# A change to a kernel

A Trainium2 kernel in Tile. Each change is traced through the code before it is run; then its result is given, and at the end why.

## The inputs

From the reference program:

~~~python
D_MODEL = 1024
BATCH = 1
SEQ = 1024
DEPTH = 1
DEC_BATCH = 8
DEC_SEQ = 8
PAST_LEN = 512
PAGE_SIZE = 128
HEAD_DIM = 64
D_MIX = D_MODEL
H_NSA = (D_MIX // 2) // HEAD_DIM
H_FOX = (D_MIX // 2) // HEAD_DIM
G_NSA = 2
R_NSA = H_NSA // G_NSA
CMP_LEN = 32
CMP_STRIDE = 16
CMP_HID = 2 * HEAD_DIM
SEL_BLOCK = 64
SEL_TOP = 16
WINDOW = 512
Q_BLOCK = 128
ROPE_THETA = 10000.0
EPS = 1e-6
NEG = -1e30
FORCED = 1e4
SIZES = [H_NSA * HEAD_DIM] + [G_NSA * HEAD_DIM] * 6 + [3 * H_NSA, H_NSA * HEAD_DIM] + [H_FOX * HEAD_DIM] * 3 + [H_FOX, H_FOX * HEAD_DIM]
SPLIT_POINTS = tuple(int(v) for v in np.cumsum(SIZES)[:-1])
N_IN = int(sum(SIZES))
kernel_name = 'nsa_fox_hymba_decode_step'
~~~

## The kernel

This version passes the check below. Parts that the changes do not touch are left out, as marked.

~~~python
import math
from contextlib import ExitStack
import numpy as np
import concourse.bass as bass
import concourse.tile as tile
from concourse import mybir
from concourse.bass import ds
from concourse._compat import with_exitstack
F32 = mybir.dt.float32
F32R = mybir.dt.float32r
F16 = mybir.dt.float16
BF16 = mybir.dt.bfloat16
# ... lines 13 to 16 left out
PSUM = bass.MemoryType.PSUM
D = 1024
NT = 8
# ... lines 20 to 23 left out
NEG = -1e30
SHIFT = 5.5
TINY = 1e-30
def shape_constants():
    c = {}
    ident = np.eye(128, dtype=np.float32)
    tri = (np.arange(128)[:, None] <= np.arange(128)[None, :]).astype(np.float32)
    c["c_ident"] = ident
    c["c_tri"] = np.concatenate([tri, np.ones((128, 384), np.float32)], 1)
    dm = np.where(np.arange(128)[None, :] > np.arange(128)[:, None], NEG, 0).astype(np.float32)
    fm = np.where(np.arange(128)[None, :] < np.arange(128)[:, None], NEG, 0).astype(np.float32)
    c["c_mask"] = np.concatenate([dm, fm], 1)
    q = np.arange(T).reshape(NT, 128)
    st = np.where(np.arange(63)[None, None, :] * 16 + 31 <= q[:, :, None], 0, NEG).astype(np.float32)
    half = np.concatenate([st.reshape(T, 63).T, np.full((1, T), NEG, np.float32)], 0)
    c["c_stairt"] = np.concatenate([half, half], 0)
    st[:, :, 0] = 0
    st = np.concatenate([st, np.full((NT, 128, 1), NEG, np.float32)], 2)
    c["c_stair"] = np.ascontiguousarray(st.transpose(1, 0, 2))
# ... lines 43 to 70 left out
    c["c_rope"] = cs
    return c
def bc(ap, shape):
    return ap.to_broadcast(shape)
@with_exitstack
def layer_kernel(ctx, tc, a, o):
    nc = tc.nc
    P = ctx.enter_context(tc.tile_pool(name="const", bufs=1))
    SX = ctx.enter_context(ExitStack())
    SC = ctx.enter_context(ExitStack())
# ... lines 81 to 83 left out
    ident = P.tile([128, 128], F32, name="ident")
    ones = P.tile([128, 128], F32, name="ones")
# ... lines 86 to 88 left out
    nc.vector.memset(nhalf, -0.5)
    va16 = P.tile([128, NT, 4, 130], F16, name="va16")
    gate = P.tile([128, 9, 8, 3], F32, name="gate")
    fbx = P.tile([128, 9, 8], F32, name="fbx")
    logf = P.tile([128, 9, 8], F32, name="logf")
    gains = P.tile([128, 6, 64], F32, name="gains")
    bfb = P.tile([128, 8], F32, name="bfb")
    maskb = P.tile([128, 256], BF16, name="maskb")
    maskw = P.tile([128, 512], BF16, name="maskw")
    PJ = P
    identb = P.tile([128, 128], BF16, name="identb")
    vsc = P.tile([128, 4, 2], F32, name="vsc")
    zs = P.tile([128, 4], F32, name="zs")
    qs = P.tile([64, 2, 8, 64], F32, name="qs")
    nc.vector.memset(va16[:, :, :, 64:65], 1.0)
    ck_p = P.tile([63, 2, 64], F32, name="ck_p")
    cv_p = P.tile([63, 2, 65], F32, name="cv_p")
    nc.gpsimd.memset(cv_p[:, :, 64:65], 1.0)
    nc.vector.memset(fbx, 0.0)
    nc.vector.memset(gate, 0.0)
    X = SX.enter_context(tc.tile_pool(name="xt", bufs=1, side="right", reuse_waits="tile"))
    C = SC.enter_context(tc.tile_pool(name="cmp", bufs=1, reuse_waits="tile"))
    W = SX.enter_context(tc.tile_pool(name="w", bufs=2, side="right", reuse_waits="tile"))
    B = S1.enter_context(tc.tile_pool(name="work", bufs=2, side="right", reuse_waits="tile"))
    PS = S1.enter_context(tc.tile_pool(name="ps", bufs=1, space=PSUM))
    rope = B.tile([128, 9, 2, 32], F32, name="rope", bufs=1)
# ... lines 115 to 136 stand in the diff
        nc.gpsimd.tensor_tensor(st[:n, 0:1], st[:n, 1:2], nhalf[:n, 0:1], op=ALU.pow)
        nc.vector.scalar_tensor_tensor(sq[:n], x[:n], st[:n, 0:1], gb[:n], op0=ALU.mult, op1=ALU.mult)
        for h in range(2):
            p = PS.tile([128, 4, 128], F32, name="tr", bufs=2)
            for i in range(4):
                kt = 4 * h + i
                nc.tensor.transpose(p[:, i, :n], sq[:n, kt * 128:(kt + 1) * 128], ident[:n, :n])
            if t < NT:
                hi, lo = (z[:, 4 * h:4 * h + 4, t * 128:(t + 1) * 128] for z in (xth, xtl))
            else:
                hi, lo = (xts[:, 4 * h:4 * h + 4, z * 64:(z + 1) * 64] for z in (0, 1))
            nc.scalar.activation(hi, p[:, :, :n], AF.Copy)
            nc.vector.tensor_sub(lo, p[:, :, :n], hi)
    bank = {"tr": ("ctr", 1), "acc": ("acc", 4, 288), "ws": 2}
    w_in = a["w_in"][0].rearrange("(kt p) n -> p kt n", p=128)
    def load_w(cols, vcols=None, vi=None, split=None):
        n = sum(c1 - c0 for c0, c1 in cols)
        sv = W.tile([128, 24], F32, name="vst", bufs=3)
        un = W.tile([128, 4], F32, name="un", bufs=3)
        parts, st = [], []
        v0 = vcols.start if vcols is not None and vcols.start else n
        spans = [(slice(0, n), 0)] if vcols is None else [(vcols, 4)] + ([(slice(0, v0), 0)] if v0 < n else []) + (
            [(slice(vcols.stop, n), 8)] if vcols.stop < n else [])
        used = max(x for _, x in spans) + 4
        if vcols is not None and v0 == n:
            nc.gpsimd.memset(sv[:, 0:4], 0.0)
        for q in range(4):
# ... lines 164 to 168 left out
            sq = W.tile([128, 2, 288], F16, name="vsq", bufs=1)
            for c, x in spans:
                nc.scalar.activation(sq[:, :, c], s[:, :, c], AF.Square, accum_out=sv[:, x + q:x + q + 1])
            st.append(s)
        p = PS.tile([128, 12], F32, name="tr", bufs=bank["ws"])
        nc.tensor.matmul(p[:, 0:used], ones, sv[:, 0:used], start=True, stop=True)
# ... lines 175 to 179 left out
        for q in range(4):
            w = W.tile([128, 2, 2, 288], F16, name="wsp", bufs=8)
            hi, lo = (w[:, z, :, :n] for z in (0, 1))
            s = st[q][:, :, :n]
            if q % 2 if split is None else split:
# ... lines 185 to 195 left out
        if vcols is not None:
# ... lines 197 to 207 left out
    def project(w, n, t):
        ps = PS.tile([128, bank["acc"][2]], F32, name=bank["acc"][0], bufs=bank["acc"][1])
        if t < NT:
            for k in range(KT):
                for j, (x, i) in enumerate(((xth, 0), (xth, 1), (xtl, 0))):
# ... lines 213 to 216 left out
        lo = B.tile([64, 288], F32, name="slo", bufs=1)
        nc.scalar.activation(lo[:, :n], ps[64:128, :n], AF.Copy)
        s = B.tile([64, 288], F32, name="ssum", bufs=1)
# ... lines 220 to 223 left out
    def rms_scale(src, n, h, un):
        sq = B.tile([128, 4, 64], F32, name="nsq")
        ss = B.tile([128, 2, 4], F32, name="nss")
        nc.scalar.activation(sq[:n, :h], src, AF.Square)
        nc.vector.tensor_reduce(out=ss[:n, 0, :h], in_=sq[:n, :h], axis=AX.X, op=ALU.add)
# ... lines 229 to 231 left out
    def rotate(src, n, h, tab, t, dst):
        u = B.tile([128, 4, 64], F32, name="ropea")
        v = B.tile([128, 4, 64], F32, name="ropeb")
# ... lines 235 to 239 left out
    def norm_rotate(src, n, h, tab, t, dst, un):
        r = rms_scale(src, n, h, un)
        x = B.tile([128, 4, 64], F32, name="nx", bufs=1)
# ... lines 243 to 249 left out
    def rope_table(k, un):
        if k is None:
            r = B.tile([128, 9, 2, 64], F32, name="rt", bufs=1)
            for j in range(2):
                nc.gpsimd.tensor_scalar(r[:, :, 0, j * 32:(j + 1) * 32], rope[:, :, 0, :], un[:, 0:1], None, op0=ALU.mult)
            nc.vector.tensor_scalar(r[:, :, 1, 0:32], rope[:, :, 1, :], un[:, 0:1], -1.0, op0=ALU.mult, op1=ALU.mult)
            nc.gpsimd.tensor_scalar(r[:, :, 1, 32:64], rope[:, :, 1, :], un[:, 0:1], None, op0=ALU.mult)
            return r
        r = B.tile([128, 9, 2, 64], F32, name="rt", bufs=1)
        g1 = bc(gains[:, k, None, 0:32], [128, 9, 32])
        g2 = bc(gains[:, k, None, 32:64], [128, 9, 32])
        nc.vector.tensor_tensor(r[:, :, 0, 0:32], rope[:, :, 0, :], g1, op=ALU.mult)
        nc.vector.tensor_tensor(r[:, :, 0, 32:64], rope[:, :, 0, :], g2, op=ALU.mult)
        nc.vector.scalar_tensor_tensor(r[:, :, 1, 0:32], rope[:, :, 1, :], -1.0, g2, op0=ALU.mult, op1=ALU.mult)
        nc.vector.tensor_tensor(r[:, :, 1, 32:64], rope[:, :, 1, :], g1, op=ALU.mult)
# ... lines 265 to 280 left out
    def kv_tile(n):
        x = B.tile([128, 4, 64], F32, name="kv", bufs=3)
        return x
    def flat(ap):
        return ap.rearrange("p h d -> p (h d)")
    def do_cmp(ps, n, t, tab, un):
# ... lines 287 to 290 left out
        store("cmp", t, flat(kv[:n]), n)
    def do_kv(ps, n, t, tab, kind, i, un):
# ... lines 293 to 297 left out
        if t < NT:
            split_v(s[:, 2:4], va16[:, t, 2 * i:2 * i + 2], un)
            if kind == "slc":
                store("slc", t, flat(kv), n)
            elif t >= 4:
                nc.sync.dma_start(p_win[(t - 4) * 128:(t - 3) * 128], flat(kv))
            else:
                nc.sync.dma_start(kpark[t], flat(kd))
        elif kind == "slc":
            store("slc", t, flat(kv[:n]), n)
        else:
            nc.sync.dma_start(wpark, flat(kv[:n]))
            for b in range(NB):
                nc.sync.dma_start(s_win[b, 504:512], flat(kv[b * 8:b * 8 + 8]))
# ... lines 312 to 314 left out
    def do_qa(ps, n, t, tab, c, un):
        s = heads(ps[:n, 0:256], 4)
        if t < NT:
            q = kv_tile(n)
            norm_rotate(s, n, 4, tab, t, q[:], un)
            nc.sync.dma_start(qpark[t, :, 256 * c:256 * c + 256], flat(q))
        else:
            norm_rotate(s, n, 4, tab, t, qs[:, 0].rearrange("p (r g) d -> p g r d", g=2)[:, c], un)
    def do_kb(ps, n, t, c, un):
        dst = kv_tile(n)[:n]
        norm_gain(heads(ps[:n, 0:256], 4), n, 4, 4, dst, un)
        store("fox", t, flat(dst), n, 256 * c)
# ... lines 327 to 331 left out
    def do_vb(ps, n, t, c, un):
# ... lines 333 to 335 left out
        if t < NT:
            split_v(s, vb16[:, t, 4 * c:4 * c + 4], un)
        store("fox", t, flat(kv[:n]), n, 512 + 256 * c)
# ... lines 339 to 346 left out
    def do_z(ps, n, t, c, un):
# ... lines 348 to 350 left out
        th = B.tile([128, 256], F32, name="zt", tag="ropea")
        z = B.tile([128, 256], F32, name="z", tag="ropeb")
# ... lines 353 to 355 left out
    ptab = P.tile([1, 32], I32, name="ptab")
    page_regs = {}
    def page(b, j):
        if (b, j) not in page_regs:
            page_regs[b, j] = nc.sync.value_load(ptab[0:1, 4 * b + j:4 * b + j + 1], min_val=0,
                                                 max_val=a["cache_fox_kv"].shape[1] - 1)
        return page_regs[b, j]
    c_s = [C.tile([31, NB, 2, 64], F32, name=f"c_s{kv}") for kv in range(2)]
    cmp_pages = a["cache_nsa_cmp_kv"][0].rearrange("n (m p) s g d -> n m p (s g) d", p=2)
    cmp_prompt = o["p_cmp"][0, 0].rearrange("(a m p) s g d -> a m p (s g) d", a=4, p=2)
    cw2 = C.tile([128, 2, 64], F32, name="cw2")
    cbias = C.tile([128, 2, 2], F32, name="cbias")
    cw = []
    def cmp_weights():
        cw.append(C.tile([128, 2, 16, 128], F32, name="cw", tag="vb16"))
# ... lines 371 to 377 left out
    def cmp_hidden(acc, kv, n, dst):
        t = C.tile([128, 130], F32, name="hth", bufs=1)
        u = C.tile([128, 130], F32, name="hb", bufs=1)
# ... lines 381 to 383 left out
    def cmp_norm(src, n, h, dst):
        sq = C.tile([64, 4, 64], F32, name="csq", tag="ksp", bufs=1)
        ss = C.tile([64, 2, 4], F32, name="css")
        nc.scalar.activation(sq[:n, :h], src, AF.Square)
        nc.vector.tensor_reduce(out=ss[:n, 0, :h], in_=sq[:n, :h], axis=AX.X, op=ALU.add)
        nc.gpsimd.tensor_scalar(ss[:n, 1, :h], ss[:n, 0, :h], 1.0 / 64, EPS, op0=ALU.mult, op1=ALU.add)
        nc.gpsimd.tensor_tensor(ss[:n, 0, :h], ss[:n, 1, :h], nhalf[:n, :h], op=ALU.pow)
        for k in range(h):
            nc.vector.scalar_tensor_tensor(dst[:, k], src[:, k], ss[:n, 0, k:k + 1], gains[:n, 5, :],
                                           op0=ALU.mult, op1=ALU.mult)
    def cmp_pairs(loads, dst):
        st = []
        for load in loads:
            x = C.tile([128, 4, 2, 64], F32, name="cpair", bufs=4)
            load(x)
            st.append(x)
        for kv in range(2):
            p = PS.tile([128, 2, 2, 128], F32, name="ctr", bufs=1)
            for j in range(2):
                for g in range(2):
                    nc.tensor.transpose(p[:, j, g], st[j][:, 2 * kv + g].rearrange("m p d -> m (p d)"), ident)
            for g in range(2):
                nc.scalar.activation(dst(kv, g), p[:, :, g].rearrange("p j (c r) -> p r j c", r=8), AF.Copy)
    def cmp_acc(kv, n, view):
        acc = PS.tile([128, 256], F32, name="sa", bufs=1)
        for i in range(16):
            h, r = divmod(i, 8)
            nc.tensor.matmul(acc[:, 0:n], cw[0][:, kv, i], view(h, r), start=(i == 0), stop=(i == 15))
# ... lines 412 to 418 stand in the diff
            nc.sync.dma_start(pet[16 * kv:16 * kv + 16], (a["pe_cmp_k"], a["pe_cmp_v"])[kv][0].rearrange("(s p) d -> s (p d)", p=2))
        p = PS.tile([128, 2, 2, 128], F32, name="ctr", bufs=1)
        nc.tensor.transpose(p[:, 0, 0, 0:32], pet, ident[0:32, 0:32])
        for kv in range(2):
            nc.scalar.activation(cx[kv][:, :, 132:134],
                                 p[:, 0, 0, 16 * kv:16 * kv + 16].rearrange("p (h r) -> p r h", h=2), AF.Copy)
        def load(k):
            def f(x):
                for p in range(2):
                    nc.sync.dma_start(x[:, :, p], cmp_prompt[k, :, p])
            return f
        for q in range(2):
            cmp_pairs([load(2 * q), load(2 * q + 1)],
                      lambda kv, g: cx[kv][:, :, g * 66 + 32 * q:g * 66 + 32 * q + 32].rearrange("p r (j c) -> p r j c", j=2))
        for kv in range(2):
            acc = cmp_acc(kv, 133, lambda h, r: cx[kv][:, r, h:h + 133])
            nc.scalar.activation(cbias[:, kv, 0:1], acc[:, 132:133], AF.Copy)
            nc.scalar.activation(cbias[:, kv, 1:2], acc[:, 132:133], AF.Copy, scale=0.5)
            hs = C.tile([128, 130], F32, name="chs", tag="qsp", bufs=1)
            cmp_hidden(acc[:, 0:130], kv, 130, hs)
            p = PS.tile([128, 2, 2, 128], F32, name="ctr", bufs=1)
            pv_ = p[0:63, 0].rearrange("p a b -> p (a b)")[:, 0:128].rearrange("p (g d) -> p g d", g=2)
            for g in range(2):
                nc.tensor.matmul(pv_[:, g], hs[:, g * 66:g * 66 + 63], cw2[:, kv], start=True, stop=True)
            if kv == 0:
                cmp_norm(pv_, 63, 2, ck_p)
            else:
                nc.scalar.activation(cv_p[:, :, 0:64], pv_, AF.Copy)
    def cmp_cached(q):
        cy = [C.tile([128, 8, 4, 34], F32, name=f"cy{kv}", tag=f"cy{kv}") for kv in range(2)]
# ... lines 449 to 460 left out
        for kv in range(2):
            acc = cmp_acc(kv, 128, lambda h, r: cy[kv][:, r, :, h:h + 32])
            hs = C.tile([128, 130], F32, name="chs", tag="qsp", bufs=1)
            cmp_hidden(acc[:, 0:128], kv, 128, hs[:, 0:128])
            p = PS.tile([128, 2, 2, 128], F32, name="ctr", bufs=1)
# ... lines 466 to 476 left out
    def sample_compressed():
        qbn = C.tile([128, NB, 64], F32, name="qbn", tag="cpair", bufs=4)
        nc.gpsimd.memset(qbn, 0.0)
        p = PS.tile([128, 512], F32, name="ctr", bufs=1)
        pq = p[:, 0:256].rearrange("p (r b t) -> p r b t", r=4, b=8)
        for r in range(4):
            nc.tensor.transpose(p[:, r * 64:(r + 1) * 64], flat(qs[:, 0, 2 * r:2 * r + 2]), ident[0:64, 0:64])
# ... lines 484 to 487 left out
        kct = C.tile([128, NB, 32], F32, name="kct", tag="cpair", bufs=4)
        p = PS.tile([128, 512], F32, name="ctr", bufs=1)
        for b in range(NB):
            nc.tensor.transpose(p[:, b * 32:b * 32 + 31], flat(c_s[0][:, b]), ident[0:31, 0:31])
        pk = p[:, 0:256].rearrange("p (b n) -> p b n", b=NB)
        nc.scalar.activation(kct[:, :, 0:31], pk[:, :, 0:31], AF.Copy)
        p = PS.tile([128, 256], F32, name="sa", bufs=1)
# ... lines 495 to 497 left out
        cp = C.tile([64, NB, 32], F32, name="ccp", tag="cpair", bufs=4)
        cl = C.tile([64, 3, NB], F32, name="ccl", bufs=1)
# ... lines 500 to 505 left out
        p = PS.tile([128, 512], F32, name="ctr", bufs=1)
        for b in range(NB):
            nc.tensor.transpose(p[0:31, b * 64:(b + 1) * 64], cp[:, b, 0:31], ident[0:64, 0:64])
        cpt = C.tile([31, NB, 64], F32, name="ccpt", tag="cy0")
        nc.scalar.activation(cpt.rearrange("p b r -> p (b r)"), p[0:31], AF.Copy)
        oc = C.tile([64, NB, 64], F32, name="coc", tag="cy1")
        for q in range(4):
            p = PS.tile([128, 256], F32, name="sa", bufs=1)
# ... lines 514 to 519 left out
        p = PS.tile([128, 512], F32, name="ctr", bufs=1)
        for b in range(NB):
            nc.tensor.transpose(p[0:64, b * 64:(b + 1) * 64], oc[:, b], ident[0:64, 0:64])
        o0 = C.tile([64, 8, 64], F32, name="o0", tag="cpair", bufs=4)
        nc.scalar.activation(o0.rearrange("d h (b t) -> d b h t", b=NB),
                             p[0:64].rearrange("d (b h t) -> d b h t", b=NB, h=8), AF.Copy)
        nc.sync.dma_start(otpark, o0)
    def finish_gates():
        nc.vector.tensor_scalar(gate, gate, 1.0, 0.5, op0=ALU.add, op1=ALU.mult)
        for k in range(2):
            gk = gate[:, 0:NT, :, 1 + k]
            nc.vector.tensor_scalar(gk, gk, vsc[:, k, 1:2], None, op0=ALU.mult)
        lw = B.tile([128, 5, 72], F32, name="lw", tag="rt", bufs=1)
        x = fbx.rearrange("p t h -> p (t h)")
        nc.vector.scalar_tensor_tensor(lw[:, 0], x, -1.0, x, op0=ALU.mult, op1=ALU.max)
        nc.scalar.activation(lw[:, 1], lw[:, 0], AF.Exp, scale=-1.0)
        nc.vector.tensor_scalar(lw[:, 2], lw[:, 1], 2.0, None, op0=ALU.add)
        nc.vector.reciprocal(lw[:, 2], lw[:, 2])
        nc.vector.tensor_tensor(lw[:, 1], lw[:, 1], lw[:, 2], op=ALU.mult)
        nc.vector.tensor_tensor(lw[:, 2], lw[:, 1], lw[:, 1], op=ALU.mult)
        nc.vector.tensor_scalar(lw[:, 3], lw[:, 2], 1.0 / 17, None, op0=ALU.mult)
        for k in (15, 13, 11, 9, 7, 5, 3):
            nc.vector.scalar_tensor_tensor(lw[:, 3], lw[:, 3], 1.0 / k, lw[:, 2], op0=ALU.add, op1=ALU.mult)
        nc.vector.scalar_tensor_tensor(lw[:, 3], lw[:, 3], 1.0, lw[:, 1], op0=ALU.add, op1=ALU.mult)
        nc.vector.tensor_scalar(lw[:, 4], x, 0.0, None, op0=ALU.min)
        nc.vector.scalar_tensor_tensor(logf.rearrange("p t h -> p (t h)"), lw[:, 3], -2.0, lw[:, 4],
                                       op0=ALU.mult, op1=ALU.add)
        nc.sync.dma_start(o["p_logf"][0, 0].rearrange("(t p) h -> p t h", p=128), logf[:, 0:8])
        nc.sync.dma_start(o["s_logf"][0].rearrange("b t h -> (b t) h"), logf[0:64, 8])
    cpark = nc.dram_tensor("cpark", (2, 8, T), F32).ap()
    km, qm, k1, q1 = [], [], [], []
# ... lines 551 to 559 stand in the diff
        pc = PS.tile([128, NT, 8], F32, name="ctr", bufs=1)
        nc.tensor.matmul(pc, tri, logf[:, 0:NT], start=True, stop=False)
        for j in range(NT - 1):
            nc.tensor.matmul(pc[:, j + 1:], ones, bc(logf[:, j:j + 1], [128, NT - 1 - j, 8]),
                             start=False, stop=(j == NT - 2))
        nch = C.tile([128, NT, 16], F32R, name="nch")
        nc.scalar.activation(nch[:, :, 0:8], pc, AF.Copy, scale=-1.0)
        nc.vector.scalar_tensor_tensor(nch[:, :, 8:16], pc, -1.0, f32(nch[:, :, 0:8]), op0=ALU.mult, op1=ALU.subtract)
        for h in range(2):
            p = PS.tile([128, 512], F32, name="ctr", bufs=1)
            for t in range(4):
                nc.tensor.transpose(p[0:16, t * 128:(t + 1) * 128], f32(nch[:, 4 * h + t]), ident)
            cdec = C.tile([16, 512], F32R, name="cdec", tag="ksp", bufs=1)
            nc.scalar.activation(cdec, p[0:16], AF.Copy)
            nc.sync.dma_start(cpark.rearrange("x h t -> (x h) t")[:, 512 * h:512 * h + 512], f32(cdec))
    lp = P.tile([128, 4, NB, 8], F32, name="slp")
    def load_logf():
        logf_pages = a["cache_fox_logf"][0]
        for b in range(NB):
            for j in range(4):
                nc.sync.dma_start(lp[:, j, b], logf_pages[ds(page(b, j), 1)].rearrange("o t h -> (o t) h"))
    def fox_first():
        fox_operands(C, ("c_s0", "c_s1", "cy0", "cy1"))
        fox_load(0)
        fox_prep(0)
    def split_heads(src, hi, lo):
        nc.scalar.activation(hi, src, AF.Copy)
        nc.gpsimd.tensor_sub(lo, src, f32(hi))
    def transposed(sc):
        p = PS.tile([128, 4, 128], F32, name=bank["tr"][0], bufs=bank["tr"][1])
        for t in range(4):
            nc.tensor.transpose(p[:, t], f32(sc[:, t]), ident)
# ... lines 592 to 594 left out
    def fox_load(h):
        kq[h] = kq[h + 1] = r = []
        for src in (kfox[:, :, 0], qbpark):
            for j in range(2):
                x = C.tile([128, 4, 2, 64], F32, name="kql", tag="cpair", bufs=4)
                nc.sync.dma_start(x, src[:, 4 * j:4 * j + 4, h:h + 2])
                r.append(x)
    def fox_prep(h):
        i = h % 2
        nc.sync.dma_start(f32(km[i][64:66]), cpark[:, h])
        for j in range(2):
            c = slice(512 * j, 512 * j + 512)
            ks = C.tile([128, 4, 128], F32R, name="ksp", bufs=1)
            split_heads(kq[h][j][:, :, h % 2], ks[:, :, 0:64], ks[:, :, 64:128])
            nc.scalar.activation(k1[i][:, c], transposed(ks), AF.Copy)
            qsp = C.tile([128, 4, 128], F32R, name="qsp", bufs=1)
            split_heads(kq[h][2 + j][:, :, h % 2], qsp[:, :, 64:128], qsp[:, :, 0:64])
            nc.vector.tensor_copy(q1[i][:, c], transposed(qsp))
        nc.sync.dma_start(f32(km[i][0:64]), f32(k1[i][0:64]))
        nc.sync.dma_start(f32(qm[i][0:64]), f32(q1[i][64:128]))
# ... lines 615 to 625 left out
    def pv(po, hi, lo, blocks, v, first, last):
        for x, (b, s) in enumerate(blocks):
            c = slice(b * 128, b * 128 + 128)
# ... lines 629 to 633 left out
    def put_max(m, rows, q, cols):
        n, k = m.shape[1], m.shape[1] // 4
        p = PM.tile([128, 128], F32, name=bank["smax"][0], bufs=bank["smax"][1])
        nc.tensor.transpose(p[0:n], m, ident)
# ... lines 638 to 642 left out
    def causal_max(s, m0, m):
        junk = PJ.tile([128, 512], BF16, name="junk", bufs=1)
        n = s.shape[1]
        nc.vector.tensor_tensor_reduce(out=junk[:, :n], in0=s, in1=maskw[:, 512 - n:512], scale=1.0, scalar=m0,
                                       op0=ALU.add, op1=ALU.max, accum_out=m)
    def fox_max(h, c):
# ... lines 649 to 651 left out
        for x in range(4):
            t = 4 * c + x
            for s in range(c + 1):
# ... lines 655 to 657 left out
                nc.tensor.matmul(p[:, :n], qm[i][0:66, t * 128:(t + 1) * 128], km[i][0:66, k0 * 128:k0 * 128 + n],
# ... lines 659 to 662 left out
                    nc.vector.tensor_reduce(out=mst[:, s, x:x + 1], in_=p[:, :n], axis=AX.X, op=ALU.max)
        put_max(m, 96, qm[i], slice(512 * c, 512 * c + 512))
    def fox_attend(h, c):
        i = h % 2
        po = PM.tile([128, 4, 65], F32, name="pv", bufs=bank["pv"][1])
        last = 4 * c + 3
        for j in range(last + 1):
            x0 = max(0, j - 4 * c)
            cols = slice(512 * c + 128 * x0, 512 * c + 512)
            n = 512 - 128 * x0
            ps = PM.tile([128, 512], F32, name="st", bufs=2)
            nc.tensor.matmul(ps[:, :n], km[i][0:97, j * 128:(j + 1) * 128], qm[i][0:97, cols], start=True, stop=False)
            nc.tensor.matmul(ps[:, :n], k1[i][:, j * 128:(j + 1) * 128], q1[i][:, cols], start=False, stop=j < 4 * c)
            if j >= 4 * c:
                nc.tensor.matmul(ps[:, 0:128], identb, maskb[:, 128:256], start=False, stop=True)
            hi, lo = exp_split(ps, 128, n)
            pv(po, hi, lo, [(x - x0, x) for x in range(x0, 4)], vb16[:, j, h], j == 0, j == last)
            fill(rate)
        l = B2.tile([128, 2, 4], F32, name="l")
        nc.vector.reciprocal(l[:, 1], po[:, :, 64])
        nc.vector.tensor_scalar(l[:, 0], l[:, 1], vsc[:, 2 + h // 4, 1:2], None, op0=ALU.mult)
        if i == 0:
            obt[c] = B2.tile([128, 4, 2, 64], F32, name="obt")
        nc.vector.tensor_tensor(obt[c][:, :, i], po[:, :, 0:64], bc(l[:, 0, :, None], [128, 4, 64]), op=ALU.mult)
        if i:
# ... lines 688 to 697 stand in the diff
    chunks += [("kb", [(2328, 2584)], 0), ("kb", [(2584, 2840)], 1)]
    chunks += [("qb", [(1816, 2072)], 0), ("qb", [(2072, 2328)], 1)]
    chunks += [("vb", [(2840, 3096)], 0), ("vb", [(3096, 3352)], 1)]
    chunks += [("z", [(1304, 1560)], 0), ("z", [(1560, 1816)], 1), ("z", [(3360, 3616)], 2), ("z", [(3616, 3872)], 3)]
    tabs = {"cmp": None, "slc": 1, "win": 2, "qa": 0}
    background = {1: [cmp_weights, cmp_prompt_tokens], 2: [lambda: cmp_cached(0)], 3: [lambda: cmp_cached(1)],
                  4: [lambda: cmp_cached(2)], 5: [lambda: cmp_cached(3)], 6: [sample_compressed],
                  7: [setup_masks, finish_gates], 8: [fox_decay, load_logf], 9: [fox_first]}
    win_rows = a["cache_nsa_win_kv"][0].rearrange("b t s g d -> b t (s g d)")
    def load_chunk(ci):
        kind, cols, c = chunks[ci]
        vi = {"slc": 0, "win": 1, "vb": 2 + c}.get(kind)
        return load_w(cols, None if vi is None else slice(128, 256) if vi < 2 else slice(0, 256), vi,
                      True if kind == "z" else None)
    def project_chunk(ci, tab, wn):
        kind, cols, c = chunks[ci]
        w, n, un = wn
# ... lines 715 to 723 stand in the diff
                do_cmp(ps, r, t, tab[0], un)
            elif kind in ("slc", "win"):
                do_kv(ps, r, t, tab[0], kind, 0 if kind == "slc" else 1, un)
                if kind == "win":
                    do_gates(ps, r, t, un)
            elif kind == "qa":
                do_qa(ps, r, t, tab[0], c, un)
            elif kind == "kb":
                do_kb(ps, r, t, c, un)
            elif kind == "qb":
                do_qb(ps, r, t, c, un)
            elif kind == "vb":
                do_vb(ps, r, t, c, un)
            else:
# ... lines 738 to 751 stand in the diff
        nc.tensor.matmul(p[:, 0:8], ones, g8[:, 1], start=True, stop=True)
# ... lines 753 to 770 stand in the diff
            nc.vector.tensor_scalar(gains[:, i, :], gains[:, i, :], 0.125, None, op0=ALU.mult)
    tab = []
    first_loads()
# ... lines 774 to 779 stand in the diff
            nc.vector.memset(vb16[:, :, :, 64:65], 1.0)
        w = loaded
        for t in project_chunk(ci, tab, w):
            if t == 1:
                loaded = load_chunk(ci + 1)
            if t == 3:
                for f in background.get(ci, ()):
                    f()
    S1.close()
    PM = ctx.enter_context(tc.tile_pool(name="psm", bufs=1, space=PSUM, reuse_waits="tile"))
    SP = ctx.enter_context(ExitStack())
    PS = SP.enter_context(tc.tile_pool(name="ps2", bufs=1, space=PSUM, reuse_waits="tile"))
    bank.update({"smax": ("smax", 2), "tr": ("tr", 1), "acc": ("acc", 2, 512), "pv": ("pv", 1), "ws": 1})
    C2 = SC.enter_context(tc.tile_pool(name="fxc", bufs=1, reuse_waits="tile"))
    B2 = SC.enter_context(tc.tile_pool(name="fxw", bufs=2, reuse_waits="tile"))
    S2 = ctx.enter_context(ExitStack())
    B = S2.enter_context(tc.tile_pool(name="work2", bufs=2, side="right", reuse_waits="tile"))
    BE = B2
    fox_operands(C2, ("km1", "qm1", "k11", "q11"))
    def rest():
        w = loaded
        for ci in range(11, 15):
            n = None
            for t in project_chunk(ci, tab, w):
                if t == 1 and ci < 14:
                    n = load_chunk(ci + 1)
# ... lines 806 to 837 left out
    PS = ctx.enter_context(tc.tile_pool(name="ps3", bufs=1, space=PSUM, reuse_waits="tile"))
    SMAX, PV, CTR = 2, 1, 3
# ... lines 840 to 867 left out
    def nsa_keys(t):
        ks = B2.tile([128, 4, 128], F32R, name="nks", bufs=1)
        kn = B2.tile([128, 4, 64], F32, name="kn")
        nc.sync.dma_start(flat(kn[:, 0:2]), outs["slc"][0][t * 128:(t + 1) * 128, 0:128])
        nc.sync.dma_start(flat(kn[:, 2:4]), p_win[(t - 4) * 128:(t - 3) * 128, 0:128] if t >= 4 else kpark[t])
        split_heads(kn, ks[:, :, 0:64], ks[:, :, 64:128])
        p = turned(t)
        for i in range(4):
            nc.tensor.transpose(p[:, i * 128:(i + 1) * 128], f32(ks[:, i]), ident)
        pk = p.rearrange("p (i n) -> p i n", i=4)
        c = slice(t * 128, (t + 1) * 128)
        nc.scalar.activation(k1a[:, :, c], pk, AF.Copy)
        nc.sync.dma_start(f32(kma[0:64, :, c]), f32(k1a[0:64, :, c]))
    def nsa_queries(t):
# ... lines 882 to 886 left out
        for g in range(2):
            p = turned(t)
            for i in range(4):
                nc.tensor.transpose(p[:, i * 128:(i + 1) * 128], f32(qsp[:, 4 * g + i]), ident)
            q1 = B2.tile([128, 512], F32R, name="nq1", bufs=4)
            qm = B2.tile([128, 512], F32R, name="nqm", bufs=4)
            nc.gpsimd.memset(qm[64:67].bitcast(F32), 0.0)
            nc.scalar.activation(q1, p, AF.Copy)
            nc.sync.dma_start(f32(qm[0:64]), f32(q1[64:128]))
            r.append((q1, qm))
        return r
    def nsa_max(g, t, qm):
        m = B2.tile([128, 3, 4], F32, name="nm")
        m2 = B2.tile([128, 2, 4], F32, name="nm2")
        for k in range(2):
# ... lines 902 to 905 left out
            for s, (j0, j1) in enumerate(parts):
                n = (j1 - j0) * 128
                c = 512 // n
                for r0 in range(0, 4, c):
# ... lines 910 to 912 left out
                    masks = [(slice(n - 128, n), 0)] if diag and c > 1 else []
                    masks += [(slice(0, 128), 128)] if k == 1 and j0 == t - 4 else []
                    for r in range(c):
                        nc.tensor.matmul(pr[:, r], qm[0:67, (r0 + r) * 128:(r0 + r + 1) * 128],
                                         kma[0:67, 2 * k + g, j0 * 128:j1 * 128], start=r == 0,
                                         stop=not masks and r == c - 1, skip_group_check=True)
                    for x, (z, b) in enumerate(masks):
                        nc.tensor.matmul(pr[:, :, z], identb, bc(maskb[:, None, b:b + 128], [128, c, 128]), start=False,
# ... lines 921 to 927 left out
        for r in range(4):
            nc.tensor.matmul(pr[:, r], qm[0:67, r * 128:(r + 1) * 128], kmc[0:67, g, 64 * g:64 * g + 64],
                             start=r == 0, stop=False, skip_group_check=True)
        nc.tensor.matmul(pr, identb, bc(stair[:, t:t + 1], [128, 4, 64]), start=False, stop=True, skip_group_check=True)
        nc.vector.tensor_reduce(out=m[:, 2], in_=pr, axis=AX.X, op=ALU.max)
        put_max(m.rearrange("p k r -> p (k r)"), 64, qm, slice(0, 512))
# ... lines 934 to 945 left out
    def nsa_attend(g, t, q1, qm, oa):
        for k in range(2):
            lo = 0 if k == 0 else max(0, t - 4)
            po = PM.tile([128, 4, 65], F32, name="pv", bufs=PV)
            for j0 in range(lo, t + 1, 2):
# ... lines 951 to 953 left out
                for x, j in enumerate(js):
                    c = slice(j * 128, (j + 1) * 128)
                    diag, far = j == t, k == 1 and j == t - 4
                    ps = PM.tile([128, 512], F32, name="st", bufs=2)
                    nc.tensor.matmul(ps, kma[0:67, 2 * k + g, c], qm[0:67], start=True, stop=False)
                    nc.tensor.matmul(ps, k1a[:, 2 * k + g, c], q1, start=False, stop=not (diag or far))
                    if diag or far:
                        mk = maskb[:, 128:256] if diag else maskb[:, 0:128]
                        nc.tensor.matmul(ps, identb, bc(mk[:, None, :], [128, 4, 128]), start=False, stop=True)
# ... lines 963 to 966 left out
                for x, j in enumerate(js):
                    s = slice(512 * x, 512 * x + 512)
# ... lines 969 to 971 left out
    def nsa_compressed(t, qq, oa):
        pc = B3.tile([128, 512], F32, name="pc", bufs=1)
        ps = PM.tile([128, 512], F32, name="st", bufs=2)
        for g in range(2):
            q1, qm = qq[g]
            nc.tensor.matmul(ps, kmc[0:67, g], qm[0:67], start=g == 0, stop=False)
            nc.tensor.matmul(ps, k1c[:, g], q1, start=False, stop=False)
        nc.tensor.matmul(ps, identb, bc(stairt[:, None, t * 128:(t + 1) * 128], [128, 4, 128]), start=False, stop=True)
# ... lines 980 to 1001 left out
    for g in range(2):
        nc.tensor.transpose(p[:, g * 64:(g + 1) * 64], f32(csp[:, g]), ident[0:64, 0:64])
    for g in range(2):
        z = slice(64 * g, 64 * g + 64)
# ... lines 1006 to 1012 left out
    B5 = S5.enter_context(tc.tile_pool(name="sfw", bufs=2, side="right", reuse_waits="tile"))
# ... lines 1014 to 1029 left out
    for new, c in ((knew, 0), (vnew, 1)):
        nc.sync.dma_start(flat(new[0:64, 0:2]), outs["slc"][1][:, 128 * c:128 * c + 128])
        nc.sync.dma_start(flat(new[0:64, 2:4]), wpark[:, 128 * c:128 * c + 128])
        nc.sync.dma_start(flat(new[0:64, 4:12]), outs["fox"][1][:, 512 * c:512 * c + 512])
    nc.gpsimd.memset(qf, 0.0)
    p = PS.tile([128, 512], F32, name="ctr", bufs=CTR)
    for x in range(6):
        nc.tensor.transpose(p[:, x * 64:(x + 1) * 64], flat(knew[:, 2 * x:2 * x + 2]), ident[0:64, 0:64])
    nc.scalar.activation(ktn.rearrange("p x t -> p (x t)"), p[:, 0:384], AF.Copy)
    p = PS.tile([128, 512], F32, name="ctr", bufs=CTR)
    for x in range(4):
        nc.tensor.transpose(p[:, x * 64:(x + 1) * 64], flat(qs[:, 1, 2 * x:2 * x + 2]), ident[0:64, 0:64])
    for q in range(2):
        z = slice(64 * q, 64 * q + 64)
        nc.scalar.activation(qf[z, :, :, 8 * q:8 * q + 8].rearrange("p b c t -> p c b t"),
                             p[z, 0:256].rearrange("p (c b t) -> p c b t", c=4, b=NB), AF.Copy)
    def sample_decay():
        nc.gpsimd.dma_start(spread.rearrange("p b r -> p (b r)"), a["c_spread"])
        st = B5.tile([128, 512], F32, name="sst", tag="skt", bufs=2)
        nc.sync.dma_start(st, a["c_tri"])
# ... lines 1050 to 1053 left out
        p = PS.tile([128, 512], F32, name="ctr", bufs=CTR)
        for j in range(4):
            nc.tensor.matmul(p[0:64, 128 * j:], lp[:, j].rearrange("p b h -> p (b h)"), st[:, 0:512 - 128 * j],
                             start=(j == 0), stop=(j == 3))
        p2 = PS.tile([128, 512], F32, name="ctr", bufs=CTR)
        for j in range(4):
            nc.tensor.matmul(p2[0:64, 0:64], lp[:, j].rearrange("p b h -> p (b h)"), ones[:, 0:64], start=(j == 0), stop=False)
        nc.tensor.matmul(p2[0:64, 0:64], l8.rearrange("p b h -> p (b h)"), st[0:64, 0:64], start=False, stop=True)
        for q, c in ((p[0:64], slice(0, 512)), (p2[0:64, 0:64], slice(512, 576))):
# ... lines 1063 to 1065 left out
    def sample_bank():
        early[1] += 1
        if early[0] and early[1] % 5 in (1, 3):
            return PM.tile([128, 512], F32, name="st", bufs=2)
        return PS.tile([128, 512], F32, name="ctr", bufs=CTR)
    def softmax_rows(s, e):
        st = B5.tile([128, 8], F32, name="sms")
        nc.vector.tensor_reduce(out=st[:, 0:1], in_=s, axis=AX.X, op=ALU.max)
        nc.vector.tensor_reduce(out=st[:, 1:2], in_=e, axis=AX.X, op=ALU.max)
        nc.vector.tensor_scalar(st[:, 2:3], st[:, 0:1], st[:, 1:2], -1.0, op0=ALU.max, op1=ALU.mult)
        pr = B5.tile([128, 640], F32, name="spr")
        nc.gpsimd.memset(pr[:, 576:640], 0.0)
        nc.scalar.activation(pr[:, 0:512], s, AF.Exp, bias=st[:, 2:3], accum_out=st[:, 3:4])
        nc.scalar.activation(pr[:, 512:576], e, AF.Exp, bias=st[:, 2:3], accum_out=st[:, 4:5])
        nc.vector.tensor_tensor(st[:, 6:7], st[:, 3:4], st[:, 4:5], op=ALU.add)
        nc.vector.reciprocal(st[:, 7:8], st[:, 6:7])
        return pr, st[:, 7:8]
    def probs_t(pr):
        pt = B5.tile([128, 5, 128], F32, name="spt")
        p = sample_bank()
        for j in range(4):
            nc.tensor.transpose(p[:, j * 128:(j + 1) * 128], pr[:, j * 128:(j + 1) * 128], ident)
        nc.scalar.activation(pt[:, 0:4].rearrange("p j r -> p (j r)"), p, AF.Copy)
        p = sample_bank()
        nc.tensor.transpose(p[:, 0:128], pr[:, 512:640], ident)
        nc.vector.tensor_copy(pt[:, 4], p[:, 0:128])
        return pt
    def sample_nsa(b):
# ... lines 1094 to 1099 left out
        for x in (sl, wi):
            p = sample_bank()
            for j in range(4):
                nc.tensor.transpose(p[:, j * 128:(j + 1) * 128], x[:, j, 0:128], ident)
# ... lines 1104 to 1107 left out
        r = [slice(64 * x, 64 * x + 64) for x in range(2)]
# ... lines 1109 to 1111 left out
        nc.tensor.matmul(s[r[1], 0:8], identb[:, 64:128], cnew[:, 512:520], start=False, stop=True, skip_group_check=True)
        p = sample_bank()
        for x in range(2):
            nc.tensor.matmul(p[r[x], 0:64], identb[:, r[x]], cnew[:, 64 * b:64 * b + 64], start=True, stop=False,
# ... lines 1116 to 1119 left out
    def sample_nsa_out(b, pages, pr, rl):
        r = [slice(64 * x, 64 * x + 64) for x in range(2)]
# ... lines 1122 to 1126 left out
        for j in range(5):
            for x, pg in enumerate(pages):
# ... lines 1129 to 1131 left out
                else:
                    nc.tensor.matmul(po[r[x], 0:128], pt[:, 4, r[x]], flat(vnew[:, 2 * x:2 * x + 2]), start=False,
                                     stop=True, skip_group_check=True)
        on = B5.tile([128, 64], F32, name="son")
        for q in range(4):
            z = slice(32 * q, 32 * q + 32)
            nc.scalar.activation(on[z], po[z, (q % 2) * 64:(q % 2) * 64 + 64], AF.Copy, scale=rl[z])
        p = sample_bank()
        nc.tensor.transpose(p[0:64, 0:128], on, ident)
# ... lines 1141 to 1143 left out
    def sample_fox(b):
# ... lines 1145 to 1155 left out
        for c in range(4):
            p = sample_bank()
            for j in range(4):
                nc.tensor.transpose(p[:, j * 128:(j + 1) * 128], k[j][:, c * 128:(c + 1) * 128], ident)
            nc.scalar.activation(kt[:, c], p, AF.Copy)
        yield
        r = [slice(32 * c, 32 * c + 32) for c in range(4)]
# ... lines 1163 to 1166 left out
        nc.tensor.matmul(p[:, 0:64], identb, cnew[:, 64 * b:64 * b + 64], start=False, stop=False, skip_group_check=True)
# ... lines 1168 to 1172 left out
    def sample_fox_out(b, v, pr, rl):
        r = [slice(32 * c, 32 * c + 32) for c in range(4)]
# ... lines 1175 to 1193 left out
        nc.tensor.transpose(p[0:64, 0:128], on, ident)
# ... lines 1195 to 1198 left out
    def sample_step(b, scores, finish):
# ... lines 1200 to 1202 left out
        live = [*pending, *([run()] if scores is not None else [])]
        while live:
            for g in live[:]:
                if next(g, live) is live:
# ... lines 1207 to 1209 left out
        pending[:] = [finish(b, *r)] if scores is not None else []
# ... lines 1211 to 1246 left out
    for k in range(4):
# ... lines 1248 to 1250 left out
        p = PS.tile([128, 512], F32, name="ctr", bufs=CTR)
        for h in range(8):
            nc.tensor.transpose(p[0:64, h * 64:(h + 1) * 64], ot[k][:, h], ident[0:64, 0:64])
# ... lines 1254 to 1264 left out
    B6 = ctx.enter_context(tc.tile_pool(name="outw", bufs=1, side="right", reuse_waits="tile"))
    w_out = a["w_out"][0].rearrange("(kt p) n -> p kt n", p=128)
    woh = W3.tile([128, KT, D], F32R, name="woh")
    wol = W3.tile([128, KT, D], F32R, name="wol")
    def load_wout(k):
        for h in range(2):
            c = slice(512 * h, 512 * h + 512)
            st = B6.tile([128, 512], F32, name="wos", bufs=2)
            nc.sync.dma_start(st, w_out[:, k, c])
            nc.scalar.activation(woh[:, k, c], st, AF.Copy)
            nc.gpsimd.tensor_sub(wol[:, k, c], st, f32(woh[:, k, c]))
    def project_out(t, oa):
        n = 128 if t < NT else 64
        z = B6.tile([128, D], F32, name="z", bufs=1)
# ... lines 1279 to 1282 left out
        else:
            oa, obl = os_[:, 0], flat(os_[:, 1])
        u = z
        oa = flat(oa)
        for i in range(4):
            c = slice(256 * i, 256 * i + 256)
# ... lines 1289 to 1294 left out
        for h in range(2):
            p = PS.tile([128, 4, 128], F32, name="ctr", bufs=CTR)
            for i in range(4):
                k = 4 * h + i
                nc.tensor.transpose(p[:, i, :n], u[:n, k * 128:(k + 1) * 128], ident[:n, :n])
            s = slice(4 * h, 4 * h + 4)
            nc.scalar.activation(uh[:, s, :n], p[:, :, :n], AF.Copy)
            nc.vector.tensor_sub(ul[:, s, :n], p[:, :, :n], f32(uh[:, s, :n]))
        x = B6.tile([128, D], F32, name="xr", bufs=1)
        nc.sync.dma_start(x[:n], xp[t * 128:(t + 1) * 128] if t < NT else xs_flat)
        for h in range(2):
            c = slice(512 * h, 512 * h + 512)
            ps = PS.tile([128, 512], F32, name="ctr", bufs=CTR)
            if t == NT:
                sample_product(ps, uh, lambda i, k: (woh, wol)[i][:, k, c])
            else:
                for k in range(KT):
                    for j, (l, w) in enumerate(((uh, woh), (uh, wol), (ul, woh))):
# ... lines 1313 to 1320 left out
    def out_part(t, ks, src, z, uh, ul):
# ... lines 1322 to 1324 left out
        for i in range(0, m, 2):
            c = slice(128 * i, 128 * i + 256)
            nc.vector.scalar_tensor_tensor(u[:, c], src[:, c], zs[:n, (ks.start + i) // 2:(ks.start + i) // 2 + 1], u[:, c],
                                           op0=ALU.mult, op1=ALU.mult)
        p = PS.tile([128, 4, 128], F32, name="ctr", bufs=CTR)
        for i in range(m):
            nc.tensor.transpose(p[:, i, :n], u[:, i * 128:(i + 1) * 128], ident[:n, :n])
        nc.scalar.activation(uh[:, ks, :n], p[:, 0:m, :n], AF.Copy)
        nc.vector.tensor_sub(ul[:, ks, :n], p[:, 0:m, :n], f32(uh[:, ks, :n]))
    def project_last(t, oa):
        n = 128 if t < NT else 64
        z = B6.tile([128, D], F32, name="z", bufs=1)
        nc.sync.dma_start(z[:n], zpark[t, :n])
        x = B6.tile([128, D], F32, name="xr", bufs=1)
        nc.sync.dma_start(x[:n], xp[t * 128:(t + 1) * 128] if t < NT else xs_flat)
        if t < NT:
            obl = B6.tile([128, 512], F32, name="obl", bufs=1)
            nc.sync.dma_start(obl, obpark[t].rearrange("p h d -> p (h d)"))
            nsa, fox = flat(oa), obl
        else:
            nsa, fox = flat(os_[:, 0]), flat(os_[:, 1])
# ... lines 1346 to 1349 left out
        ps = [PS.tile([128, 512], F32, name="ctr", bufs=CTR) for _ in range(2)]
        for ks, src in ((slice(4, 8), fox), (slice(0, 2), nsa[:, 0:256]), (slice(2, 4), nsa[:, 256:512])):
            out_part(t, ks, src, z, uh, ul)
            for h in range(2):
                c = slice(512 * h, 512 * h + 512)
                terms = ((uh, woh), (uh, wol)) if t == NT else ((uh, woh), (uh, wol), (ul, woh))
                for k in range(ks.start, ks.stop):
                    for j, (l, w) in enumerate(terms):
# ... lines 1358 to 1360 left out
        for h in range(2):
            c = slice(512 * h, 512 * h + 512)
# ... lines 1363 to 1388 left out
_INS = ['x_prompt', 'x_sample', 'cache_nsa_cmp_kv', 'cache_nsa_slc_kv', 'cache_nsa_win_kv', 'cache_fox_kv',
        'cache_fox_logf', 'page_table', 'g_norm', 'w_in', 'b_f', 'gq_a', 'gk_cmp', 'gk_slc', 'gk_win',
        'pe_cmp_k', 'pe_cmp_v', 'w_cmp1_k', 'w_cmp2_k', 'w_cmp1_v', 'w_cmp2_v', 'gq_b', 'gk_b', 'w_out']
# ... lines 1392 to 1397 left out
def kernel(**inputs):
# ... lines 1399 to 1410 left out
    for i, (name, shape) in enumerate(_OUTS):
# ... lines 1412 to 1416 left out
~~~

## The check

Each version is built for the chip and then run in the instruction-level simulator with its race detector on. The run must end, and the outputs must be finite and agree with the reference within bounds. A version can fail by a data race, a semaphore race, a deadlock, NaN or inf, wrong values, a read of memory that it has not written, or a refusal by the build. The simulator fills memory that was never written with NaN and refuses most reads of bytes that still belong to an earlier tile. Tile gives a tile its slot at its first write; tiles of one tag take their slots in the order in which the code first writes them, while other ready work may be reordered; a deadlock over slots is found when the kernel is built.

## Change 1, to the kernel above

~~~diff
--- before.py
+++ after.py
@@ -115,22 +115,20 @@
     xth = X.tile([128, KT, T], F16, name="xth")
     xtl = X.tile([128, KT, T], F16, name="xtl")
     xts = X.tile([128, KT, 128], F16, name="xts")
-    xbuf = C.tile([128, 4, D], F32, name="xbuf", tag="vb16")
     gb = C.tile([128, D], F32, name="gb", tag="cy0")
-    sqx = C.tile([128, D], F32, name="sqx", tag="cy1")
     gmax = X.tile([128, 4], F32, name="gmax")
     g8 = X.tile([128, 2, 8], F32, name="g8")
-    grow = C.tile([1, D + 392], F32, name="grow")
+    grow = C.tile([1, 392], F32, name="grow")
     xs_flat = a["x_sample"].rearrange("b t d -> (b t) d")
     xp = a["x_prompt"][0]
     def load_x(t):
         n = 128 if t < NT else 64
-        x = xbuf[:, t % 3]
+        x = B.tile([128, D], F32, name="xin", bufs=5)
         nc.sync.dma_start(x[:n], xp[t * 128:(t + 1) * 128] if t < NT else xs_flat)
         return x, n
     def x_tile(t):
         x, n = load_x(t)
-        sq = sqx if t % 2 else xbuf[:, 3]
+        sq = B.tile([128, D], F32, name="xsq")
         st = B.tile([128, 2], F32, name="xst")
         nc.scalar.activation(sq[:n], x[:n], AF.Square, accum_out=st[:n, 0:1])
         nc.gpsimd.tensor_scalar(st[:n, 1:2], st[:n, 0:1], gmax[:n, 0:1], gmax[:n, 3:4], op0=ALU.mult, op1=ALU.add)
@@ -412,7 +410,7 @@
         return acc
     def cmp_prompt_tokens():
         cx = [C.tile([128, 8, 134], F32, name=f"cx{kv}", tag=f"cy{kv}") for kv in range(2)]
-        pet = C.tile([32, 128], F32, name="cpe", tag="ksp", bufs=1)
+        pet = C.tile([32, 128], F32, name="cpe", tag="grow")
         for kv in range(2):
             nc.gpsimd.memset(cx[kv][:, :, 64:66], 0.0)
             nc.gpsimd.memset(cx[kv][:, :, 130:132], 0.0)
@@ -551,9 +549,10 @@
     def fox_operands(pool, tags):
         for r, n, tag in zip((km, qm, k1, q1), ("km", "qm", "k1", "q1"), tags):
             r.append(pool.tile([128, T], F32R, name=f"{n}{len(r)}", tag=tag))
-        nc.gpsimd.memset(km[-1][64:96].bitcast(F32), 0.0)
-        nc.gpsimd.memset(km[-1][96:128].bitcast(F32), 1.0)
-        nc.gpsimd.memset(qm[-1][64:96].bitcast(F32), 1.0)
+        e = nc.gpsimd if pool is C else nc.vector
+        e.memset(km[-1][64:96].bitcast(F32), 0.0)
+        e.memset(km[-1][96:128].bitcast(F32), 1.0)
+        e.memset(qm[-1][64:96].bitcast(F32), 1.0)
     def fox_decay():
         tri = C.tile([128, 128], F32, name="tri")
         nc.sync.dma_start(tri, a["c_tri"][:, 0:128])
@@ -688,10 +687,12 @@
             nc.sync.dma_start(obpark[4 * c:4 * c + 4, :, h - 1:h + 1].rearrange("t p h d -> p t (h d)"),
                               obt[c].rearrange("p t h d -> p t (h d)"))
     def setup_masks():
-        nc.gpsimd.dma_start(maskb, a["c_mask"])
-        nc.gpsimd.memset(maskw[:, 0:384], 0.0)
-        nc.gpsimd.dma_start(maskw[:, 384:512], a["c_mask"][:, 0:128])
-        nc.gpsimd.dma_start(identb, a["c_ident"])
+        st = B.tile([128, 4, 64], F32, name="ropea")
+        nc.sync.dma_start(flat(st), a["c_mask"])
+        nc.scalar.activation(maskb, flat(st), AF.Copy)
+        nc.vector.memset(maskw[:, 0:384], 0.0)
+        nc.scalar.activation(maskw[:, 384:512], flat(st[:, 0:2]), AF.Copy)
+        nc.scalar.activation(identb, ident, AF.Copy)
     chunks = [("cmp", [(512, 768)], 0)]
     chunks += [("slc", [(768, 1024)], 0), ("win", [(1024, 1304), (3352, 3360)], 0)]
     chunks += [("qa", [(0, 256)], 0), ("qa", [(256, 512)], 1)]
@@ -715,9 +716,10 @@
         if kind in tabs and c == 0:
             tab[:] = [rope_table(tabs[kind], un)]
         for t in range(9):
-            if ci == 0 and t < 8:
-                x_tile(t + 1)
-                if t == 2:
+            if ci == 0:
+                if t < 7:
+                    x_tile(t + 2)
+                if t == 4:
                     setup_rows()
             ps, r = project(w, n, t)
             if kind == "cmp":
@@ -738,14 +740,9 @@
                 do_z(ps, r, t, c, un)
             yield t
     def first_loads():
-        nc.scalar.dma_start(grow[:, 0:D], a["g_norm"])
         nc.scalar.dma_start(g8[:, 0], a["g_norm"][0].rearrange("(p k) -> p k", k=8))
+        nc.scalar.dma_start(gb, a["g_norm"].to_broadcast([128, D]))
         nc.scalar.dma_start(ident, a["c_ident"])
-        for i, n in enumerate(("gq_a", "gk_slc", "gk_win", "gq_b", "gk_b", "gk_cmp")):
-            nc.gpsimd.dma_start(grow[:, D + 64 * i:D + 64 * i + 64], a[n])
-        nc.gpsimd.dma_start(grow[:, D + 384:D + 392], a["b_f"])
-        nc.gpsimd.dma_start(rope, a["c_rope"])
-        nc.gpsimd.dma_start(ptab, a["page_table"].rearrange("(one b) j -> one (b j)", one=1))
         nc.vector.memset(ones, 1.0)
         nc.vector.tensor_tensor(g8[:, 1], g8[:, 0], g8[:, 0], op=ALU.mult)
         p = PS.tile([128, 512], F32, name="tr", bufs=2)
@@ -753,18 +750,19 @@
         nc.vector.tensor_reduce(out=gmax[:, 1:2], in_=p[:, 0:8], axis=AX.X, op=ALU.add)
         nc.vector.tensor_scalar(gmax[:, 0:1], gmax[:, 1:2], 2.0 ** -30, 1e-30, op0=ALU.mult, op1=ALU.max)
         nc.vector.tensor_scalar(gmax[:, 3:4], gmax[:, 0:1], D * EPS, None, op0=ALU.mult)
-        for h in range(2):
-            c = slice(512 * h, 512 * h + 512)
-            p = PS.tile([128, 512], F32, name="tr", bufs=2)
-            nc.tensor.matmul(p, ones[0:1], grow[:, c], start=True, stop=True)
-            nc.vector.tensor_copy(gb[:, c], p)
     def setup():
         nc.gpsimd.tensor_scalar(gmax[:, 2:3], gmax[:, 0:1], float(D), None, op0=ALU.mult)
         nc.gpsimd.tensor_tensor(gmax[:, 2:3], gmax[:, 2:3], nhalf[:, 0:1], op=ALU.pow)
         nc.vector.reciprocal(gmax[:, 2:3], gmax[:, 2:3])
+    def setup_loads():
+        nc.sync.dma_start(rope, a["c_rope"])
+        for i, n in enumerate(("gq_a", "gk_slc", "gk_win", "gq_b", "gk_b", "gk_cmp")):
+            nc.sync.dma_start(grow[:, 64 * i:64 * i + 64], a[n])
+        nc.sync.dma_start(grow[:, 384:392], a["b_f"])
+        nc.sync.dma_start(ptab, a["page_table"].rearrange("(one b) j -> one (b j)", one=1))
     def setup_rows():
         p = PS.tile([128, 512], F32, name="tr", bufs=2)
-        nc.tensor.matmul(p[:, 0:392], ones[0:1], grow[:, D:D + 392], start=True, stop=True)
+        nc.tensor.matmul(p[:, 0:392], ones[0:1], grow[:, 0:392], start=True, stop=True)
         nc.scalar.activation(gains.rearrange("p i d -> p (i d)"), p[:, 0:384], AF.Copy)
         nc.vector.tensor_copy(bfb, p[:, 384:392])
         for i in (0, 3):
@@ -774,6 +772,8 @@
     x_tile(0)
     setup()
     loaded = load_chunk(0)
+    x_tile(1)
+    setup_loads()
     for ci in range(11):
         if ci == 9:
             vb16 = C.tile([128, NT, 8, 130], F16, name="vb16", tag="vb16")
~~~

### Trace

1. Hunks in order.
 - Input staging: `xbuf` (tag vb16) and `sqx` (tag cy1) go. B gains `xin` (bufs=5) and `xsq` (default 2). `grow` shrinks to `[1, 392]`.
 - `pet` moves from tag ksp to tag grow, in C.
 - `fox_operands`: engine of three memsets becomes Vector when the pool is not C.
 - `setup_masks`: SWDGE casts are replaced by an F32 stage (tag ropea), ScalarE copies and a Vector memset.
 - `project_chunk`: x tiles run two ahead; `setup_rows` moves from t=2 to t=4.
 - `first_loads`: `gb` comes by broadcast DMA; the small loads leave.
 - `gb` matmul loop removed; `setup_loads` added; `setup_rows` slices start at 0.
 - `x_tile(1)` and `setup_loads()` stand after `load_chunk(0)`.

2. Is every x tile made exactly once and before its projection? Before the loop: `x_tile(0)`, `x_tile(1)`. At ci=0, t=0 makes 2, t=1 makes 3, t=3 makes 5, t=6 makes 8, t=7 and t=8 make none. All of 0 to 8 are present. `project(w, n, t)` comes after `x_tile(t + 2)` in the same trip, so tile 8 is written two trips before its read. For t=8, `load_x` loads 64 rows and all reads use `[:n]` with n=64, so the unwritten half of `xin` is never read.

3. Can the `xin` or `xsq` rotation deadlock? `xin` for tile 5 takes the slot of tile 0, whose readers are the Square and the `scalar_tensor_tensor`. Tile 8 takes tile 3's slot. `xsq` for tile 2 takes tile 0's slot, whose last readers are the eight transposes into `tr`. Those need `ident`, loaded on the scalar queue with no slot wait, and a `tr` bank freed by the readers of an earlier `tr` tile. Each wait points to work that stands earlier in the code. `load_chunk(0)` between tiles 0 and 1 fills only four of eight `wsp` buffers; its staging lines are left out, but nothing in it now waits for a later x tile.

4. Does the square alias its data? The Square writes `sq`, and `scalar_tensor_tensor` then overwrites `sq[:n]` from `x[:n]`. These are separate slots; the write-after-write on `sq` is between ScalarE and VectorE and is a tracked tile dependence. The waits that `xbuf[:, t % 3]` carried are replaced by slot reuse.

5. `gb`: who writes it before its first read? `nc.scalar.dma_start(gb, a["g_norm"].to_broadcast([128, D]))` covers all 128 partitions and 1024 columns. `g_norm` has one row (it was loaded as `grow[:, 0:D]` on one partition). The repeated element is on the source side; the Trainium skill's DMA page allows a source to repeat and forbids only a destination that names an element twice. There is no cast, both F32. The old ones-row product gave the same gains. Slot cy0 passes to `cx0` at ci=1, after the last read of `gb` in `x_tile(8)` at ci=0, t=6.

6. `grow`: six rows at 64*i end at 384, then `384:392` for `b_f`: exactly 392. `setup_rows` reads 0:392 into 392*4 = 1568 bytes of one bank. The reader at t=4 comes after `setup_loads()`. `pet` needs 128*4 = 512 bytes of a 1568-byte slot, and its DMAs at ci=1 wait for the matmul that read `grow`. `pet` is fully written in two 16-row halves before the transpose. Tag ksp still has `csq`, `cdec` and `ks`, so its other users keep their slot.

7. Do `gains` or `bfb` get read before trip 4? `rope_table(None, un)` reads `rope` and `un` only. `do_cmp` is partly left out, but in the old order it already ran at t=0 and t=1 before `setup_rows`; the same function cannot read `gains` at t=2 and not there unless it branches on t, and its printed ending stores raw kv. The visible readers are `rope_table(1, ...)` at ci=1, `cmp_norm` in background 1, and later chunks. All follow.

8. `rope` and `ptab`: `setup_loads()` precedes the ci loop, so the first `rope_table` at ci=0 has its writer. `ptab` is first read by `value_load` in `page`, from ci=2 on. Sync is HWDGE, which must not cast: `ptab` is I32 and is filled by sync where Pool was used, so the page table must be int32. The wrapper's conversion is left out; nothing printed shows another dtype.

9. Space. Growth: `xin` 5*4096 = 20480, `xsq` 2*4096 = 8192, less 4096 for `grow`; slots vb16 (16640) and cy1 (4352) keep their size because `vb16` and `cy1` set them. Net +24576. Printed tiles per partition: P about 21.5 KB; X 34.9 KB; C about 50.1 KB; W about 19.9 KB without its staging; B about 48.2 KB with the new tiles. That is about 174.6 KB against about 212,800 bytes. The W staging holds four tiles of 2*288*4 = 2304, so 9.2 KB, or 18.4 KB with eight. The sum stays near 193 KB, leaving roughly 20 KB for left-out tiles. The exact total cannot be formed, but it is not close on the printed lines. After `S1.close()` the additions are gone.

10. `setup_masks` at ci=7: `st` is `[128, 4, 64]`, flat 256 columns, equal to `c_mask`'s two 128-column halves. `maskb` gets all 256; `maskw[:, 384:512]` gets `flat(st[:, 0:2])`, the first 128, as before. The memset covers 0:384, so `maskw` is complete. B is still the first work pool at ci=7; ropea takes two slots in rotation with `rotate`, whose tiles are short-lived. ScalarE writing bf16 to SBUF is ordinary, and -1e30 is within bf16 range. `identb` is copied from a written `ident`. Readers of all three come after `S1.close()`.

11. `fox_operands`: for C it stays on Pool. For C2 the Vector memsets cover partitions 64:96 and 96:128 of `km` and 64:96 of `qm`, in SBUF, F32, from 32-aligned starts. The same bytes and values are written; later DMAs into `km[i][64:66]` are ordered by the tile dependence, not by the engine.

12. PSUM: two `tr` tiles disappear from `first_loads`; `x_tile(1)` adds two in the same rotation of two buffers. No group stays open across them.

13. Weighing: no fault is found. The riskiest new access is the read of `gb`, closed by the full-width broadcast DMA in `first_loads`; the remaining doubt is the 24 KiB growth beside left-out tiles. The forecast is that the build fits and the outputs agree.

Verdict before the run: it passes the check (chance of passing: 85 in 100).

### Result

The version passed the check. It also gave the right result on a Trainium2 chip.

## Why change 1 passed

A near version read memory that it had not written, or went out of bounds:

~~~text
RuntimeError: Attempt to read data for sbuf tensor rope_97 (id: 24) accessed memory that's uninitialized
~~~

From that version to this one:

~~~diff
--- before.py
+++ after.py
@@ -717,8 +717,7 @@
             tab[:] = [rope_table(tabs[kind], un)]
         for t in range(9):
-            if ci == 0 and t < 8:
-                x_tile(t + 1)
-                if t == 2:
-                    setup_loads()
+            if ci == 0:
+                if t < 7:
+                    x_tile(t + 2)
                 if t == 4:
                     setup_rows()
@@ -774,4 +773,6 @@
     setup()
     loaded = load_chunk(0)
+    x_tile(1)
+    setup_loads()
     for ci in range(11):
         if ci == 9:
~~~

The riskiest spot is the load of `rope`. The original kernel issued it in `first_loads`; the change moves it to `setup_loads`, whose place decides whether it precedes its first reader.

That reader stands before the `t` loop. At `ci` = 0 the kind is "cmp" with `c` = 0, so `tab[:] = [rope_table(tabs[kind], un)]` runs first. `tabs["cmp"]` is `None`, and that branch reads `rope[:, :, 0, :]` and `rope[:, :, 1, :]` at once. Here `setup_loads()` stands after `x_tile(1)` and before `for ci in range(11)`, so `nc.sync.dma_start(rope, a["c_rope"])` comes first in program order and Tile makes the readers wait for it.

The near version called `setup_loads()` inside the loop at `t == 2`, after `rope_table` had been traced. Its message names `rope_97` as uninitialized. The instruction is not named; likely it is one of the four operations of the `None` branch. Tile derives waits from the accesses in the order the code gives them, so a later write cannot serve an earlier read. The deciding rule, that never-written bytes may as a rule not be read, comes from the check and the message; the order comes from the code.

The other new readers of moved loads are later: `setup_rows()` at `t == 4` for `grow`, and `page` for `ptab`.

The trace in hindsight. Step 8 decided it: `setup_loads()` precedes the ci loop, so the first `rope_table` has its writer. That is the very ordering the near version broke, although step 13 ranked `gb` as the riskiest access instead. The recounted growth is 20480 + 8192 - 4096 = 24576 bytes, and the printed pools do sum to about 174.6 KB. Steps 3, 7, 8 and 9 leaned on left-out lines: the staging in `load_w`, the body of `do_cmp`, the dtype of the page table, and the unseen tiles. The pass settles that the pools fit, that no slot deadlock arises, and that the sync load of `ptab` is accepted.

To carry over. When loads are gathered into a helper that is called later, find the first reader of each loaded tile in program order, including reads made just before a loop, such as a table built from the tile, and check that the helper's call precedes it.
